# A change to a kernel

A Trainium2 kernel in raw Bass. Each change is traced through the code before it is run; then its result is given, and at the end why.

## The inputs

From the reference program:

~~~python
D_MODEL = 1024
BATCH = 1
SEQ = 1024
DEPTH = 1
CHUNK = 64
D_POOL = D_MODEL // 2
POOL_WINDOWS = (2, 4, 8, 16)
POOL_GROUPS = len(POOL_WINDOWS)
POOL_GC = D_POOL // POOL_GROUPS
D_MLSTM = D_MODEL // 2
N_HEADS = 4
HEAD_DIM = D_MLSTM // N_HEADS
CONV_K = 4
N_GROUPS = 4
EXPERTS_PER_GROUP = 8
N_EXPERTS = N_GROUPS * EXPERTS_PER_GROUP
TOP_K = 2
D_EXPERT = D_MODEL // 2
MOE_BLOCK = 128
EPS = 1e-6
SPLIT_SIZES = (D_POOL, D_MLSTM, D_MLSTM, D_MLSTM, D_MLSTM, N_HEADS, N_HEADS, D_MODEL, D_MODEL)
N_IN = sum(SPLIT_SIZES)
DEPTH_2 = 2
HEAD_DIM_2 = 64
BLOCK = 128
A_HEADS = 8
A_KV_HEADS = 2
A_WINDOW = 128
B_HEADS = 8
B_CONFIGS = ((128, 1), (512, 4), (2048, 16))
NUM_BUCKETS = 32
MAX_DISTANCE = 2048
C_HEADS = 16
C_Q_RANK = 256
C_KV_RANK = 128
C_NOPE = 64
C_ROPE = 32
C_V = 64
ROPE_THETA = 10000.0
A_WIDTH = A_HEADS * HEAD_DIM_2
A_KV_WIDTH = A_KV_HEADS * HEAD_DIM_2
B_WIDTH = B_HEADS * HEAD_DIM_2
AB_WIDTH = A_WIDTH + B_WIDTH
C_WIDTH = C_HEADS * C_V
def setup_inputs(seed=0):
    out = dict(first_inputs(seed))
    for name, value in second_inputs(seed + 1).items():
        if name != "x":
            out[name + "_2"] = value
    return out
def setup_inputs(seed=0):
    import zlib
    import numpy as np
    out = dict(_drawn_inputs(seed))
    spreads = {}
    factors = {'b_rg': 8.0,
     'b_re': 6.155,
     'norm_w_2': 8.0,
     'ab_sinks_2': 64.0,
     'c_q_norm_2': 8.0,
     'c_kv_norm_2': 8.0,
     'final_norm_2': 8.018}
    for name, (base, spread) in spreads.items():
        noise = np.random.default_rng([zlib.crc32(name.encode()), seed]).standard_normal(out[name].shape)
        drawn = base * np.exp(spread * noise) if base else spread * noise
        out[name] = __import__('jax').numpy.asarray(drawn.astype(out[name].dtype))
    for name, factor in factors.items():
        out[name] = (out[name] * factor).astype(out[name].dtype)
    return out
~~~

## The kernel

This version passes the check below. Parts that the changes do not touch are left out, as marked.

~~~python
import math
from contextlib import ExitStack
import numpy as np
import concourse.bass as bass
from concourse import mybir
ALU = mybir.AluOpType
ACT = mybir.ActivationFunctionType
AX = mybir.AxisListType
F32 = mybir.dt.float32
F32R = mybir.dt.float32r
I32 = mybir.dt.int32
P = 128
S = 1024
D = 1024
NT = S // P
KT = D // P
HALF = 512
# ... lines 18 to 44 left out
HD = 64
A_HEADS, A_KV, B_HEADS = 8, 2, 8
# ... lines 47 to 89 left out
class Scope:
# ... lines 91 to 96 left out
    def sb(self, name, shape, dt=F32):
        return self.ctx.enter_context(self.nc.sbuf_tensor(f"{self.tag}_{name}", shape, dt))
    def sem(self, name):
        self.sems.append(self.nc.alloc_semaphore(f"{self.tag}_{name}"))
        return self.sems[-1]
class Chain:
    def __init__(self, engine, sem):
        self.engine, self.sem, self.n = engine, sem, 0
# ... lines 105 to 108 left out
def multiply_split(pe, out, a, b, start, stop):
    pe.matmul(out, a[0], b[0], start=start, stop=False)
    pe.matmul(out, a[0], b[1], start=False, stop=False)
    return pe.matmul(out, a[1], b[0], start=False, stop=stop)
def low_part(dve, low, x, high):
    return dve.tensor_tensor(low, x, high.bitcast(F32), ALU.subtract)
def tiled_rows(ap):
    return ap.rearrange("(k p) n -> p k n", p=P)
def make_constants(nc, K):
    with ExitStack() as ctx:
        sc = Scope(nc, ctx, "const")
# ... lines 120 to 144 left out
def square_sum(act, K, t, scratch, summed):
    act.activation(scratch, K["X"][:, t, :], ACT.Square, accum_out=K["ss"][:, t:t + 1]).then_inc(summed, 1)
def load_x(nc, K, x):
    with ExitStack() as ctx:
        sc = Scope(nc, ctx, "load")
        squares = sc.sb("squares", [P, 2, D])
        loaded = [sc.sem(f"loaded{t}") for t in range(NT)]
        summed = sc.sem("summed")
# ... lines 153 to 166 left out
def norm_transpose(nc, K, g, tag, h_dram=None, halves=None):
    by_row = h_dram is not None
    assert not (by_row and halves is not None)
    X, ps, ident = K["X"], K["ps"], K["ident"]
    hT = K["hT"] if halves is None else None
    with ExitStack() as ctx:
        sc = Scope(nc, ctx, tag)
# ... lines 174 to 252 left out
def mixer_projections(nc, K, M, h, w_in, b_if, conv_q, conv_k, w_pool, pool_scale, invcnt):
    ps = K["ps"]
# ... lines 255 to 257 left out
    with ExitStack() as ctx:
        sc = Scope(nc, ctx, "proj")
        w = nc.alloc_sbuf_tensor_at("proj_w", [P, RING + 2, 2, KT, P], F32R, offset=M["w_at"])
        w_raw = nc.alloc_sbuf_tensor_at("proj_w_raw", [P, RING + 2, 2, KT, P], F32, offset=M["w_at"])
        raw = nc.alloc_sbuf_tensor_at("proj_raw", [P, 2, PAD + S], F32, offset=M["y_at"])
# ... lines 263 to 274 left out
        loaded = [sc.sem(f"w{i}") for i in range(RING + 2)]
        w_high, w_split = sc.sem("w_high"), sc.sem("w_split")
# ... lines 277 to 279 left out
        gate_dve, gate_act, rows = sc.sem("gate_dve"), sc.sem("gate_act"), sc.sem("rows")
# ... lines 281 to 299 left out
        with nc.Block() as block:
# ... lines 301 to 449 left out
            def _(dve):
# ... lines 451 to 488 left out
                G = M["G"]
# ... lines 490 to 501 left out
                for n in range(QK):
# ... lines 503 to 507 left out
                    for i in range(CONV_K):
                        src = raw[:, n % 2, PAD - CONV_K + 1 + i:PAD - CONV_K + 1 + i + S]
# ... lines 510 to 533 left out
    ps, ident = K["ps"], K["ident"]
# ... lines 535 to 538 left out
        sc = Scope(nc, ctx, "ml")
# ... lines 540 to 696 left out
def mixer_merge(nc, K, M, h, w_in, w_br_a, w_br_b, mT, y_dram):
    ps = K["ps"]
    with ExitStack() as ctx:
        sc = Scope(nc, ctx, "merge")
        done = sc.sem("done")
        W = split_weights(sc, 3, P, [16 * (n // 3 + 1) for n in range(2 * KT)], done, [4 * n + 4 for n in range(2 * KT)])
        w, raw = W["w"], W["raw"]
# ... lines 704 to 706 left out
        loaded = [sc.sem(f"wb{i}") for i in range(2)]
# ... lines 708 to 711 left out
        with nc.Block() as block:
# ... lines 713 to 719 left out
                    sp.dma_start(raw[:, n % 3, :, :], tiled_rows(w_in[:, col:col + P])).then_inc(W["loaded"][n % 3], 16)
# ... lines 721 to 733 left out
            def _(pe):
                for j in range(KT):
                    for which in range(2):
# ... lines 737 to 741 left out
                        src = (M["yT"], M["hmT"])[which]
                        for half in range(NH):
                            base = 4 * half
# ... lines 745 to 787 left out
def project_add(nc, K, mT, w_out, tag, x_dram=None, over_x=False):
    X, ps = K["X"], K["ps"]
    N = HALF // 2
    KH = KT // 2
    with ExitStack() as ctx:
        sc = Scope(nc, ctx, tag)
        m = sc.sb("m", [P, 2, KT, S], F32R)
        raw = sc.sb("raw", [P, 2, KH, N])
        w = sc.sb("w", [P, 2, 2, KT, N], F32R)
        loaded = [sc.sem(f"w{i}") for i in range(2)]
        done, out_sem, x_loaded = sc.sem("done"), sc.sem("out"), sc.sem("x_loaded")
        w_high, w_split, m_high, m_split = sc.sem("w_high"), sc.sem("w_split"), sc.sem("m_high"), sc.sem("m_split")
        CHUNKS = D // N
        summed = sc.sem("summed")
        with nc.Block() as block:
            @block.sync
            def _(sp):
                for p in range(2 * CHUNKS):
                    if p >= 2:
                        sp.wait_ge(w_split, p - 1)
                    n, kh = p // 2, p % 2
# ... lines 809 to 873 left out
def norm_rows(nc, K, g, tag, out, last=False):
    X = K["X"]
    with ExitStack() as ctx:
        sc = Scope(nc, ctx, tag)
# ... lines 878 to 880 left out
        g_loaded, summed, var_ready, std_ready, done, chain, stored = [sc.sem(n) for n in
# ... lines 882 to 910 left out
    hT, ps = K["hT"], K["ps"]
    NL = GROUPS + EXPERTS
    with ExitStack() as ctx:
        sc = Scope(nc, ctx, "route")
# ... lines 915 to 927 left out
        both = sc.sb("both", [P, NT, EXPERTS])
# ... lines 929 to 937 left out
        loaded, iotas, chain, logits, ranks, exp_in, exp_out = [sc.sem(n) for n in
            ("loaded", "iotas", "chain", "logits", "ranks", "exp_in", "exp_out")]
# ... lines 940 to 1053 left out
    ps, ident = K["ps"], K["ident"]
# ... lines 1055 to 1057 left out
        sc = Scope(nc, ctx, "moe")
# ... lines 1059 to 1070 left out
        loaded = [sc.sem(f"w{c}") for c in range(CH)]
# ... lines 1072 to 1188 left out
def combine(nc, K, R, y_dram):
    X = K["X"]
    DEPTH = 4
    with ExitStack() as ctx:
        sc = Scope(nc, ctx, "comb")
        yg = sc.sb("yg", [P, DEPTH, D])
        squares = sc.sb("squares", [P, 2, D])
        summed = sc.sem("summed")
        got = [sc.sem(f"got{d}") for d in range(DEPTH)]
        added = sc.sem("added")
# ... lines 1199 to 1223 left out
    return {"raw": sc.sb("raw", [P, 3, KT, width]), "w": sc.sb("w", [P, slots, 2, KT, width], F32R), "slots": slots,
            "loaded": [sc.sem(f"w{i}") for i in range(3)], "high": sc.sem("w_high"), "split": sc.sem("w_split"),
            "used": used, "used_at": used_at, "steps": steps}
# ... lines 1227 to 1240 left out
def part_of(tile, order):
    return tile if tile < QB_TILE else QB_TILE + len(ORDERS) * (tile - QB_TILE) + order
# ... lines 1243 to 1246 left out
def aligned(offset):
    return (offset + 31) // 32 * 32
def ab_projections(nc, K, va, h, oT, w_in, rel_bias, onehot, vb_dram, G_dram, parts):
    ps = K["ps"]
    SLOTS = 4
    AHEAD = 3
    STAGED = 8
    with ExitStack() as ctx:
        sc = Scope(nc, ctx, "abp")
        vs = sc.sb("vs", [P, 2, HALF])
        high = nc.alloc_sbuf_tensor_at("abp_high", [P, STAGED, HALF], F32R, offset=K["X_at"])
# ... lines 1258 to 1266 left out
        high_stored, full_stored = [[sc.sem(f"{n}_stored{i}") for i in range(STAGED)] for n in ("high", "full")]
# ... lines 1268 to 1301 left out
        W = split_weights(sc, SLOTS, P, steps, made, tile_end)
        w, raw = W["w"], W["raw"]
# ... lines 1304 to 1309 left out
        with nc.Block() as block:
# ... lines 1311 to 1319 left out
                            sp.dma_start(raw[:, s, :, j * HD:(j + 1) * HD], tiled_rows(w_in[:, c0:c0 + HD])).then_inc(W["loaded"][s], 16)
                    else:
                        sp.dma_start(raw[:, s, :, :], tiled_rows(w_in[:, col:col + P])).then_inc(W["loaded"][s], 16)
            @block.gpsimd
            def _(pool):
# ... lines 1325 to 1327 left out
                for u, (n, dst) in enumerate(units):
# ... lines 1329 to 1331 left out
                    for which, (made_of, staged, counted, stored) in enumerate(((highs, high, high_made, high_stored), (fulls, full, full_made, full_stored))):
                        for m, (v, c) in enumerate(made_of):
# ... lines 1334 to 1337 left out
                            src = staged[:, m % STAGED, :] if which else staged[:, m % STAGED, :].bitcast(F32)
# ... lines 1339 to 1381 left out
            def _(act):
# ... lines 1383 to 1385 left out
                for u, (n, dst) in enumerate(units):
# ... lines 1387 to 1410 left out
                    elif kind == "vb":
                        if dst >= 2:
                            act.wait_ge(v_stored[dst % 2], 16 * (dst // 2))
                        act.activation(vs[:, dst % 2, :], ps[:, u % 8, :], ACT.Copy).then_inc(evac, 1)
                        act.wait_ge(evac, u + 1 - parts_before[u])
                        act.dma_start(vb_dram[dst * P:(dst + 1) * P, :], vs[:, dst % 2, :]).then_inc(v_stored[dst % 2], 16)
# ... lines 1417 to 1422 left out
            def _(dve):
                dve.memset(rb[BUCKETS:BUCKETS + 1, :], NEG).then_inc(rb_ready, 1)
                split = 0
                for u, (n, dst) in enumerate(units):
# ... lines 1427 to 1429 left out
                    if is_part[u]:
                        for m, (v, c) in enumerate(fulls):
# ... lines 1432 to 1434 left out
                                dve.wait_ge(full_stored[m % STAGED], stores_until(1, m - STAGED))
                            if c == 0:
                                first = m
                                dve.wait_ge(high_made, highs.index((u, 0)) + 1)
                                dve.tensor_copy(full[:, m % STAGED, :], ps[:, u % 8, :]).then_inc(full_made, 1)
# ... lines 1440 to 1446 stand in the diff
    with ExitStack() as ctx:
# ... lines 1448 to 1465 stand in the diff
        junk = sc.sb("junk", [P, 2, 2 * P])
        sk = sc.sb("sk", [A_HEADS, 2])
        sk_loaded, sk_ready, antis, ones_set, sel_set, sel_ready = [sc.sem(n) for n in
            ("sk_loaded", "sk_ready", "antis", "ones_set", "sel_set", "sel_ready")]
        rev_loaded = [sc.sem(f"rev_loaded{i}") for i in range(4)]
        flipped, copied = sc.sem("flipped"), sc.sem("copied")
        p1_loaded = [sc.sem("p1_loaded0"), sc.sem("p1_loaded1")]
        p1_made, p1_taken = sc.sem("p1_made"), sc.sem("p1_taken")
        es_made, es_ready = sc.sem("es_made"), sc.sem("es_ready")
        ring_loaded = [sc.sem(f"ring_loaded{i}") for i in range(RING)]
        vb_loaded = [sc.sem(f"vb_loaded{i}") for i in range(VSETS)]
# ... lines 1477 to 1482 stand in the diff
            first = r * (S // STRIDES[c]) + n * P
            return ap[:, first:first + width]
        def q_place(H):
            return (H % 4, H // 4) if H < A_HEADS else (QB_TILE + (H - A_HEADS) // 2, H % 2)
        def k_place(H):
            return (KA_TILE, H // 4) if H < A_HEADS else (KB_TILE + (H - A_HEADS) // 2, H % 2)
        jobs = [(T1a, T2a, 0, 2 * i, 2 * i) for i in range(4)]
        jobs += [(T1b, T2b, c, A_HEADS + 2 * i, 4 * c + 2 * i) for c in range(2) for i in range(2)]
        jobs += [(T1c, T2c, 2, A_HEADS + 4 * i, 4 * i) for i in range(2)]
        jobs += [(T1a, T2d, c, A_HEADS + 4 + 2 * i, 4 * c + 2 * i) for c in range(2) for i in range(2)]
        G2_JOB = 10
        def table1(H, c):
            if H < A_HEADS:
                return T1a[:, H, :]
# ... lines 1497 to 1507 left out
        items, pairs, pair_end, pair_first = [], [], [], []
# ... lines 1509 to 1530 left out
        for H in range(HEADS_ALL):
# ... lines 1532 to 1537 left out
            groups += [(H, i == 0, i == len(mine) - 1, units) for i, units in enumerate(mine)]
        NG = len(groups)
        last_of = [max(g for g in range(NG) if groups[g][0] == H) for H in range(HEADS_ALL)]
        head_starts = [min(g for g in range(NG) if groups[g][0] == H) for H in range(HEADS_ALL)]
        entries = [(H, c) for H in range(HEADS_ALL) for c in range(1 if H < A_HEADS else 3)]
# ... lines 1543 to 1549 stand in the diff
            s0, s1 = head_starts[H0], last_of[H1 - 1] + 1 - LEAD
            for j, n in enumerate(todo):
                step_items[s0 + j * (s1 - s0) // len(todo)].append(n)
        COPY_LAG, INVERT_LAG, SCALE_LAG = 3, 6, 8
        copy_at = {last_of[H] + COPY_LAG: H for H in range(HEADS_ALL)}
# ... lines 1555 to 1564 stand in the diff
        def offsets(units):
            out, off = [], 0
            for u in units:
                out.append(off)
                off += u[3]
            return out, off
        def p1_slot(n):
            return ps[:, 6 + n % 2, :]
        def span_of(c, r, n):
            k0 = max(n - 1, 0) if c == 0 else 0
            return k0, ((n + 1) * P - k0 * P if c < 2 else P)
# ... lines 1576 to 1581 stand in the diff
                def reversed_strips(j):
                    T1, T2, c, h, slot = jobs[j]
                    if j >= 4:
                        sp.wait_ge(flipped, 2 * (j - 4) + 2)
                    nh, x0 = (4, P) if c == 2 else (2, 0)
                    base = G_dram[h:h + nh, c, x0:x0 + 1]
                    src = bass.AP(tensor=base.tensor, offset=base.offset, ap=[[1, P], [len(DILATIONS) * BAND, nh], [1, HALF // nh]])
                    sp.dma_start(rev[:, j % 4, :].rearrange("p (h j) -> p h j", h=nh), src).then_inc(rev_loaded[j % 4], 16)
                def tiles(e):
                    H, c = entries[e]
# ... lines 1592 to 1594 left out
                    qt, qh = q_place(H)
                    kt, kh = k_place(H)
                    sp.dma_start(kx[0:HD, s, :], parts[part_of(kt, c), 1, kh * HD:(kh + 1) * HD, :]).then_inc(ring_loaded[s], 16)
                    sp.dma_start(qx[0:HD, s, :], parts[part_of(qt, BY_PARITY if H >= A_HEADS and c == 0 else c), 1, qh * HD:(qh + 1) * HD, :]).then_inc(ring_loaded[s], 16)
                def shift_row(e):
                    H, c = entries[e]
                    G, first = (0, 0) if H < A_HEADS else (1, A_HEADS) if H < A_HEADS + 4 else (2, A_HEADS + 4)
                    if G == 0:
                        sp.wait_ge(p1_taken, group_end[G])
                    else:
                        sp.wait_ge(rows_ordered, 3 * (G - 1) + c + 1)
                    src = RR[0:A_HEADS, :] if G == 0 else shifts(G, c)
                    sp.dma_start(qx[HD:HD + 1, e % RING, :], src[H - first:H - first + 1, :].bitcast(F32)).then_inc(ring_loaded[e % RING], 16)
                rows = vb_dram.rearrange("(n p) c -> p n c", p=P)
# ... lines 1609 to 1638 left out
                def inv_load(H):
# ... lines 1640 to 1643 left out
                    sp.dma_start(rc[a:a + HD, :], den_dram[1, H, :].partition_broadcast(HD)).then_inc(inv_in, 16)
# ... lines 1645 to 1654 left out
                for g in range(END):
                    if g in tiles_at:
                        tiles(tiles_at[g])
                    for e in row_at[g] if g < NG else ():
# ... lines 1659 to 1661 left out
                    if g - COPY_LAG in last_of:
                        den_store(last_of.index(g - COPY_LAG))
                    if g - COPY_LAG - 1 in last_of:
                        den_load(last_of.index(g - COPY_LAG - 1))
                    if g - INVERT_LAG in last_of:
# ... lines 1667 to 1692 stand in the diff
                for odd in range(2):
                    half = sel.rearrange("p (i o) n -> p i o n", o=2)[:, :, odd, (1 - odd) * HD:(2 - odd) * HD]
                    pool.affine_select(out=half, in_=half, compare_op=ALU.not_equal, fill=1.0, base=-odd,
                                       pattern=[[-2, 4], [0, HD]], channel_multiplier=1).then_inc(sel_set, 1)
                pool.wait_ge(sel_set, 3)
                pool.memset(kx[HD:HD + 1, :, :], 1.0).then_inc(ones_set, 1)
# ... lines 1699 to 1712 stand in the diff
                        pool.wait_ge(inv_in, 16 * (H + 1))
                        pool.tensor_tensor(cp[rows, H % 2, :], cp[rows, H % 2, :], rc[rows, :], ALU.mult).then_inc(scaled, 1)
                        pool.wait_ge(scaled, H + 1)
                        if H < A_HEADS:
                            pool.tensor_tensor(oT[rows, H // 2, :], oT[rows, H // 2, :], cp[rows, H % 2, :], ALU.mult).then_inc(pooled, 1)
                        else:
                            gated = by_residue(oT[rows, H // 2, :], BY_PARITY)
                            pool.tensor_tensor(gated, gated, residue_runs(cp[rows, H % 2, :], BY_PARITY), ALU.mult).then_inc(pooled, 1)
            @block.tensor
            def _(pe):
                def flip(j):
# ... lines 1724 to 1728 left out
                    pe.matmul(ps[:, b1, :], anti[:, :], rev[:, j % 4, :], start=True, stop=True).then_inc(flipped, 1)
                    for n in range(4):
                        m = n if c == 2 else n ^ 1
                        mm = pe.matmul(ps[:, b2, n * P:(n + 1) * P], rev[:, j % 4, m * P:(m + 1) * P], anti[:, :], start=True, stop=True, skip_group_check=True)
                    mm.then_inc(flipped, 1)
                def maxima_item(n):
                    what, G, H, c, units = items[n]
                    if n >= 2:
                        pe.wait_ge(p1_taken, n - 1)
# ... lines 1738 to 1744 stand in the diff
                        k0, nk = span_of(c, r, i)
                        first_key = r * (S // STRIDES[c]) + k0 * P
                        pe.matmul(p1_slot(n).rearrange("p (a n) -> p a n", a=2)[:, :, 0:nk], block_of(pq[:, k % 2, :], c, r, i),
                                  pk[:, k % 2, :, first_key:first_key + nk], start=True, stop=True, skip_group_check=True).then_inc(p1_made, 1)
                        return
                    pe.wait_ge(p1_taken, units_end[G])
                    heads = A_HEADS if G == 0 else 4
                    for j in range(4):
                        u = 8 * c + 4 * units + j
                        src = mxa[:, u, :] if G == 0 else mxb[:, G - 1, u, :]
                        mm = pe.transpose(p1_slot(n)[0:heads, j * P:(j + 1) * P], src, ident[:, :])
                    mm.then_inc(p1_made, 1)
                def scores(g):
                    H, first, last, units = groups[g]
                    e = entries.index((H, units[0][0]))
# ... lines 1760 to 1764 left out
                    if g >= 2:
                        pe.wait_ge(add_done, g - 1)
# ... lines 1767 to 1775 left out
                def values(g):
# ... lines 1777 to 1817 left out
                    mm.then_inc(v_made, 1)
                pe.wait_ge(antis, 2)
# ... lines 1820 to 1822 left out
                for n in range(group_end[0] + EARLY):
# ... lines 1824 to 1830 left out
                assert nj == len(jobs)
                for g in range(NG + 2):
                    if g < NG:
                        scores(g)
                        for n in step_items[g]:
# ... lines 1836 to 1841 stand in the diff
                for j, job in enumerate(jobs):
                    b1, b2 = (2 * j) % 4, (2 * j + 1) % 4
                    T1, T2, c, h, slot = job
                    nh = 4 if c == 2 else 2
                    if j == G2_JOB:
                        act.wait_ge(p1_taken, group_end[0])
                        act.activation(RF[32:32 + A_HEADS, :], RR[0:A_HEADS, :].bitcast(F32), ACT.Exp, scale=SC_AB, bias=sk[:, 0:1]).then_inc(es_made, 1)
                    for t, (T, b) in enumerate(((T1, b1), (T2, b2))):
                        act.wait_ge(flipped, 2 * j + t + 1)
                        if t == 1 and c == 0 and h >= A_HEADS:
                            act.activation(T[:, slot:slot + nh, :].rearrange("p h (r m) -> p h r m", r=2), ps[:, b, :].rearrange("p (h m r) -> p h r m", h=nh, r=2), ACT.Copy).then_inc(copied, 1)
                        else:
                            act.activation(T[:, slot:slot + nh, :], ps[:, b, :].rearrange("p (h j) -> p h j", h=nh), ACT.Copy).then_inc(copied, 1)
                for g in range(NG + COPY_LAG):
                    if g < NG:
# ... lines 1857 to 1862 stand in the diff
                        if H >= 2:
# ... lines 1864 to 1869 stand in the diff
                    what, G, H, c, v = items[n]
                    dve.wait_ge(p1_made, n + 1)
                    heads = A_HEADS if G == 0 else 4
                    src = p1_slot(n)[0:heads, :]
                    if G == 0:
                        dve.tensor_scalar(RR[0:heads, v * HALF:(v + 1) * HALF], src, -1.0, sk[:, 1:2], ALU.mult, ALU.min).then_inc(p1_taken, 1)
                        return
                    base = 32 * G
                    cur = RF[base:base + heads, :]
                    out = cur
                    if c == 2:
                        b = (96, 0)[G - 1]
                        out = RR[b:b + heads, :]
                        if G == 2 and v == 0:
                            dve.wait_ge(s_made, last_of[A_HEADS - 1] + 1)
# ... lines 1885 to 1890 left out
                    if c:
                        src = src.rearrange("p (r m) -> p r m", r=2 * c)
                    if c == 0:
                        dve.tensor_scalar(view(cur), src, -1.0, None, ALU.mult).then_inc(p1_taken, 1)
                        return
                    dve.wait_ge(p1_taken, n - v)
                    dve.scalar_tensor_tensor(out=view(out), in0=src, scalar=-1.0, in1=view(cur), op0=ALU.mult, op1=ALU.min).then_inc(p1_taken, 1)
# ... lines 1898 to 1904 left out
                def maxima_item(n):
# ... lines 1906 to 1920 left out
                    for j in range(2):
# ... lines 1922 to 1924 left out
                        done = dve.tensor_tensor_reduce(junk[:, j, 0:nk], part, bias, 1.0, NEG / SC_AB, ALU.add, ALU.max, column(G, H[j], unit_of(c, r, i)))
                    done.then_inc(p1_taken, 1)
                def add(g):
# ... lines 1928 to 1943 left out
                    i.then_inc(add_done, 1)
# ... lines 1945 to 1959 left out
                low_part(dve, RR[64:64 + A_HEADS, :], RF[32:32 + A_HEADS, :], RR[32:32 + A_HEADS, :]).then_inc(es_ready, 1)
                for n in range(group_end[0], group_end[0] + EARLY):
                    maxima_item(n)
                for g in range(END):
                    if g < NG:
                        add(g)
                        for n in step_items[g]:
                            maxima_item(n)
                    if g in invert_at:
# ... lines 1969 to 1974 stand in the diff
        sc = Scope(nc, ctx, tag)
        x_stored, done, out_sem = sc.sem("x_stored"), sc.sem("done"), sc.sem("out")
        W = split_weights(sc, 2, P, [16 * (n // 3 + 1) for n in range(KT)], done, [2 * n + 2 for n in range(KT)])
        w, raw = W["w"], W["raw"]
        with nc.Block() as block:
            @block.sync
            def _(sp):
                for j in range(KT):
                    if j >= 3:
                        sp.wait_ge(W["split"], j - 2)
                    sp.dma_start(raw[:, j % 3, :, :], tiled_rows(w_in[:, col + j * P:col + (j + 1) * P])).then_inc(W["loaded"][j % 3], 16)
                for t in range(NT):
                    sp.dma_start(x_dram[t * P:(t + 1) * P, :], K["X"][:, t, :]).then_inc(x_stored, 16)
                sp.wait_ge(x_stored, 16 * NT)
            @block.tensor
            def _(pe):
                for j in range(KT):
                    pe.wait_ge(W["split"], j + 1)
                    for half in range(NH):
# ... lines 1994 to 2000 left out
                        mm.then_inc(done, 1)
# ... lines 2002 to 2014 left out
def latents(nc, K, C, h, w_in, q_norm, kv_norm, positions, inv_freq):
    ps, ident = K["ps"], K["ident"]
    with ExitStack() as ctx:
        sc = Scope(nc, ctx, "lat")
        raw = sc.sb("raw", [P, 2, C_LAT])
# ... lines 2020 to 2029 left out
        loaded, made, copied, summed, var_ready, std_ready, ang_ready, tables, scaled, roped, turned, chain, out_act, out_dve = [sc.sem(n) for n in
            ("loaded", "made", "copied", "summed", "var_ready", "std_ready", "ang_ready", "tables", "scaled", "roped", "turned", "chain", "out_act", "out_dve")]
        cs, sn = C["cos"], C["sin"]
        raw_loaded, w_high, w_split = [sc.sem("raw0"), sc.sem("raw1")], sc.sem("w_high"), sc.sem("w_split")
# ... lines 2034 to 2130 left out
def latent_queries(nc, K, C, w_qb):
    ps, ident = K["ps"], K["ident"]
    W = C_HEADS * C_QK
    with ExitStack() as ctx:
        sc = Scope(nc, ctx, "lq")
# ... lines 2136 to 2138 left out
        loaded, q_made, q_out, v_made, v_out, roped, turned, out_act, out_dve, chain = [sc.sem(n) for n in
# ... lines 2140 to 2222 left out
def latent_attention(nc, K, C, oT):
    ps, ident = K["ps"], K["ident"]
    NU = C_HEADS * NT
    with ExitStack() as ctx:
        sc = Scope(nc, ctx, "lattn")
# ... lines 2228 to 2235 left out
        with nc.Block() as block:
# ... lines 2237 to 2292 left out
            def _(act):
# ... lines 2294 to 2297 left out
                def probabilities(u):
                    w = (u % NT + 1) * P
                    act.wait_ge(m_ready, u + 1)
                    src = ps[:, 2 * (u % 2):2 * (u % 2) + 2, :].rearrange("p a n -> p (a n)")
# ... lines 2302 to 2305 left out
                for u in range(NU):
# ... lines 2307 to 2318 left out
                    for r, (b0, b1) in enumerate(pieces[u], first_piece[u]):
                        act.wait_ge(turned, r + 1)
                        src = ps[:, 4 + r % 2, :].rearrange("p (b t) -> p b t", t=P)
                        act.activation(pT[half][:, b0:b1, (i % 4) * P:(i % 4 + 1) * P], src[:, 0:b1 - b0, :], ACT.Copy).then_inc(pt_out, 1)
            @block.vector
            def _(dve):
                link = Chain(dve, chain)
                def maxima(u):
# ... lines 2327 to 2329 left out
                    src = ps[:, 2 * (u % 2):2 * (u % 2) + 2, :].rearrange("p a n -> p (a n)")
# ... lines 2331 to 2355 left out
def build(nc, A, out, invcnt, onehot, inv_freq):
    with ExitStack() as ctx:
        def sb(name, shape, dt=F32):
            return ctx.enter_context(nc.sbuf_tensor(name, shape, dt))
        ctx.enter_context(nc.allow_non_contiguous_dma(reason="gains and taps of one element a partition"))
        x_at = aligned(nc.sbuf_base)
        K = {
# ... lines 2363 to 2365 left out
            "ps": ctx.enter_context(nc.psum_tensor("ps", [P, 8, HALF], F32)),
# ... lines 2367 to 2371 left out
        with ExitStack() as mctx:
            h = mctx.enter_context(nc.sbuf_tensor("mix_h", [P, 2, KT, S], F32R))
            norm_transpose(nc, K, A["g_mix"][0], "n1", halves=h)
            def msb(name, shape, dt=F32):
                return mctx.enter_context(nc.sbuf_tensor("mix_" + name, shape, dt))
            M = {"y_at": aligned(nc.sbuf_base), "g_head_dram": A["g_head"][0]}
            span = msb("yT", [P, 4 * (PAD + S)])
            M.update({"yT": span[:, 0:4 * S].rearrange("p (g s) -> p g s", s=S), "hmT": msb("hmT", [P, HEADS, S]), "ghead": msb("ghead", [P, HEADS])})
            with ExitStack() as ictx:
                def isb(name, shape, dt=F32):
                    return ictx.enter_context(nc.sbuf_tensor("mixin_" + name, shape, dt))
# ... lines 2383 to 2394 left out
        project_add(nc, K, K["X"], A["w_out"][0], "wout", x_dram=A["x"][0], over_x=True)
        with ExitStack() as ectx:
            def esb(name, shape, dt=F32):
                return ectx.enter_context(nc.sbuf_tensor("routed_" + name, shape, dt))
            h_dram = nc.dram_tensor("h_rows", [S, D], F32).ap()
# ... lines 2400 to 2402 left out
            with nc.sbuf_tensor("hT_moe", [P, KT, S], F32) as hT:
                K["hT"] = hT
                norm_transpose(nc, K, A["g_ffn"][0], "n2", h_dram)
                route(nc, K, R, A["w_rg"][0], A["b_rg"][0], A["w_re"][0], A["b_re"][0], slot_tok)
            experts(nc, K, R, h_dram, y_dram, A["w_e_gate"][0], A["w_e_up"][0], A["w_e_down"][0])
            combine(nc, K, R, y_dram)
        x3_dram = nc.dram_tensor("x3_rows", [S, D], F32).ap()
        norm_rows(nc, K, A["g_final"], "nf", x3_dram)
# ... lines 2411 to 2425 stand in the diff
            oT = cctx.enter_context(nc.sbuf_tensor("c_oT", [P, KT, S], F32))
            with ExitStack() as qctx:
                def qsb(name, shape):
                    return qctx.enter_context(nc.sbuf_tensor("c_" + name, shape, F32))
                C = {"ckvT": qsb("ckvT", [P, S]), "kT": qsb("kT", [C_QK, 2, S]), "wkv": qsb("wkv", [P, C_HEADS * (C_NOPE + C_V)]),
                     "w_kvb": A["c_w_kvb_2"][0], "cos": qsb("cos", [P, NT, ROPE_HALF]), "sin": qsb("sin", [P, NT, ROPE_HALF]),
                     "cqT": qsb("cqT", [P, QR_T, S]),
                     "v": K["X"]}
                with nc.sbuf_tensor("c_h", [P, 2, KT, S], F32R) as h:
                    norm_transpose(nc, K, A["norm_w_2"][1], "n4", halves=h)
                    gate(nc, K, h, oT, w_c, C_LAT, "cz", x4_dram)
                    latents(nc, K, C, h, w_c, A["c_q_norm_2"][0], A["c_kv_norm_2"][0], A["positions_2"][0], inv_freq)
                q = qsb("q", [C_QK, C_HEADS, S])
                C["qT"] = lambda h: q[:, h:, :]
                latent_queries(nc, K, C, A["c_w_qb_2"][0])
                latent_attention(nc, K, C, oT)
# ... lines 2442 to 2447 left out
def kernel(**inputs):
# ... lines 2449 to 2454 left out
    def give(name, a):
        arrays[f"in_{name}_dram"] = a
        return nc.dram_tensor(f"in_{name}_dram", a.shape, _mybir.dt.from_np(a.dtype), kind="ExternalInput").ap()
# ... lines 2458 to 2466 left out
~~~

## The check

Each version is built for the chip and then run in the instruction-level simulator with its race detector on. The run must end, and the outputs must be finite and agree with the reference within bounds. A version can fail by a data race, a semaphore race, a deadlock, NaN or inf, wrong values, a read of memory that it has not written, or a refusal by the build. The simulator fills memory that was never written with NaN and refuses most reads of bytes that still belong to an earlier tile.

## Change 1, to the kernel above

~~~diff
--- before.py
+++ after.py
@@ -1440,7 +1440,85 @@
                             else:
                                 dve.wait_ge(full_made, first + 1)
                                 dve.tensor_copy(residue_runs(full[:, m % STAGED, :], c), by_residue(full[:, first % STAGED, :], c)).then_inc(full_made, 1)
-def ab_attention(nc, K, va, oT, vb_dram, G_dram, parts, den_dram, sinks):
+OUT_N = HALF // 2
+OUT_KH = KT // 2
+OUT_CHUNKS = D // OUT_N
+def output_projection(nc, sc, oT_at, high_at, raw_at, w_at):
+    names = ("w_high", "w_split", "m_high", "m_split", "done", "added", "x_loaded", "summed")
+    O = {n: sc.sem("out_" + n) for n in names}
+    O["loaded"] = [sc.sem(f"out_w{i}") for i in range(2)]
+    O["high"] = [nc.alloc_sbuf_tensor_at(f"{sc.tag}_out_high{k}", [P, S], F32R, offset=high_at[k]) for k in range(KT)]
+    O["low"] = nc.alloc_sbuf_tensor_at(sc.tag + "_out_low", [P, KT, S], F32R, offset=oT_at)
+    O["raw"] = nc.alloc_sbuf_tensor_at(sc.tag + "_out_raw", [P, 2, OUT_KH, OUT_N], F32, offset=raw_at)
+    O["w"] = [nc.alloc_sbuf_tensor_at(f"{sc.tag}_out_w{i}", [P, 2, KT, OUT_N], F32R, offset=w_at[i]) for i in range(2)]
+    return O
+def load_out_weights(sp, O, w_out, p):
+    n, kh = p // 2, p % 2
+    if p >= 2:
+        sp.wait_ge(O["w_split"], p - 1)
+    src = w_out[kh * OUT_KH * P:(kh + 1) * OUT_KH * P, n * OUT_N:(n + 1) * OUT_N]
+    sp.dma_start(O["raw"][:, p % 2, :, :], tiled_rows(src)).then_inc(O["loaded"][p % 2], 16)
+def high_out_weights(act, O, p):
+    n, ks = p // 2, slice((p % 2) * OUT_KH, (p % 2 + 1) * OUT_KH)
+    if n >= 2:
+        act.wait_ge(O["done"], NT * (n - 1))
+    act.wait_ge(O["loaded"][p % 2], 16 * (p // 2 + 1))
+    act.activation(O["w"][n % 2][:, 0, ks, :], O["raw"][:, p % 2, :, :], ACT.Copy).then_inc(O["w_high"], 1)
+def low_out_weights(dve, O, p):
+    n, ks = p // 2, slice((p % 2) * OUT_KH, (p % 2 + 1) * OUT_KH)
+    dve.wait_ge(O["w_high"], p + 1)
+    low_part(dve, O["w"][n % 2][:, 1, ks, :], O["raw"][:, p % 2, :, :], O["w"][n % 2][:, 0, ks, :]).then_inc(O["w_split"], 1)
+def high_out_rows(act, O, oT, k):
+    act.activation(O["high"][k][:, :], oT[:, k, :], ACT.Copy).then_inc(O["m_high"], 1)
+def low_out_rows(dve, O, oT, k):
+    dve.wait_ge(O["m_high"], k + 1)
+    low_part(dve, O["low"][:, k, :], oT[:, k, :], O["high"][k][:, :]).then_inc(O["m_split"], 1)
+def out_bank(ps, u):
+    i = (u + NT) % (2 * NT)
+    return ps[:, i // 2, (i % 2) * OUT_N:(i % 2 + 1) * OUT_N]
+def multiply_out(pe, ps, O):
+    def product(u, k):
+        t, w = u % NT, O["w"][(u // NT) % 2]
+        cols = slice(t * P, (t + 1) * P)
+        return multiply_split(pe, out_bank(ps, u), (O["high"][k][:, cols], O["low"][:, k, cols]), (w[:, 0, k, :], w[:, 1, k, :]), k == 0 and (u >= NT or u % 2 == 0), k == KT - 1 and (u >= NT or u % 2 == 1))
+    pe.wait_ge(O["w_split"], 2)
+    for k in range(KT):
+        pe.wait_ge(O["m_split"], k + 1)
+        for u in range(NT):
+            mm = product(u, k)
+            if k == KT - 1 and u % 2:
+                mm.then_inc(O["done"], 2)
+    for u in range(NT, OUT_CHUNKS * NT):
+        if u % NT == 0:
+            pe.wait_ge(O["w_split"], 2 * (u // NT) + 2)
+        if u >= 2 * NT:
+            pe.wait_ge(O["added"], u - 2 * NT + 1)
+        for k in range(KT):
+            mm = product(u, k)
+        mm.then_inc(O["done"], 1)
+def add_out(dve, K, O):
+    X, ps = K["X"], K["ps"]
+    dve.wait_ge(O["x_loaded"], 16 * NT)
+    for u in range(OUT_CHUNKS * NT):
+        n, t = u // NT, u % NT
+        if t == 0 and n + 2 < OUT_CHUNKS:
+            for p in (2 * n + 4, 2 * n + 5):
+                if n:
+                    low_out_weights(dve, O, p)
+        dve.wait_ge(O["done"], u + 1)
+        cols = slice(n * OUT_N, (n + 1) * OUT_N)
+        dve.tensor_tensor(X[:, t, cols], X[:, t, cols], out_bank(ps, u), ALU.add).then_inc(O["added"], 1)
+        if t == NT - 1 and n == 0:
+            for p in (4, 5):
+                low_out_weights(dve, O, p)
+def square_sums_out(act, K, O):
+    act.wait_ge(O["w_split"], 2 * OUT_CHUNKS)
+    for t in range(NT):
+        act.wait_ge(O["added"], (OUT_CHUNKS - 1) * NT + t + 1)
+        if t >= 2:
+            act.wait_ge(O["summed"], t - 1)
+        square_sum(act, K, t, O["raw"][:, t % 2, :, :].rearrange("p k n -> p (k n)"), O["summed"])
+def ab_attention(nc, K, va, va_at, oT, oT_at, vb_dram, G_dram, parts, den_dram, sinks, w_out, x_dram):
     ps, ident = K["ps"], K["ident"]
     HEADS_ALL = A_HEADS + B_HEADS
     RING, SUMS = 4, 3
@@ -1448,18 +1526,26 @@
         sc = Scope(nc, ctx, "att")
         kx, qx = [nc.alloc_sbuf_tensor_at(f"att_{n}", [P, RING, S], F32, offset=K["X_at"] + i * RING * S * 4) for i, n in enumerate(("kx", "qx"))]
         cp = sc.sb("cp", [P, 2, S])
-        pq, pk = sc.sb("pq", [P, 2, S], F32R), sc.sb("pk", [P, 2, 2, S], F32R)
+        pq_at = aligned(nc.sbuf_base)
+        pq = sc.sb("pq", [P, 2, S], F32R)
+        pk_at = aligned(nc.sbuf_base)
+        pk = sc.sb("pk", [P, 2, 2, S], F32R)
         VSETS = 4
         vb_at = aligned(nc.sbuf_base)
         vb = sc.sb("vb", [P, VSETS, NT, 3 * HD])
         rev_at = vb_at + 2 * NT * 3 * HD * 4
         rev = nc.alloc_sbuf_tensor_at("att_rev", [P, 4, HALF], F32, offset=rev_at)
         anti = nc.alloc_sbuf_tensor_at("att_anti", [P, P], F32, offset=rev_at + 4 * HALF * 4)
-        T1a, T1b, T1c = sc.sb("T1a", [P, 8, 2 * P]), sc.sb("T1b", [P, 8, 2 * P]), sc.sb("T1c", [P, B_HEADS, P])
+        T1_at = aligned(nc.sbuf_base)
+        T1a, T1b = sc.sb("T1a", [P, 8, 2 * P]), sc.sb("T1b", [P, 8, 2 * P])
+        T1c_at = aligned(nc.sbuf_base)
+        T1c = sc.sb("T1c", [P, B_HEADS, P])
+        T2_at = aligned(nc.sbuf_base)
         T2a, T2b, T2d, T2c = sc.sb("T2a", [P, 8, 2 * P]), sc.sb("T2b", [P, 8, 2 * P]), sc.sb("T2d", [P, 8, 2 * P]), sc.sb("T2c", [P, B_HEADS, P])
         sT = sc.sb("sT", [P, SUMS, HALF])
         mxa, mxb = sc.sb("mxa", [P, 8, A_HEADS]), sc.sb("mxb", [P, 2, 24, 4])
         RR, RF = sc.sb("RR", [P, S], F32R), sc.sb("RF", [P, S])
+        selden_at = aligned(nc.sbuf_base)
         selden = sc.sb("selden", [P, A_HEADS, P], F32R)
         rc = nc.alloc_sbuf_tensor_at("att_rc", [P, S], F32, offset=K["sel_at"])
         rt = sc.sb("rt", [P, 2, NT])
@@ -1477,6 +1563,8 @@
         rows_ordered, pk_zero = sc.sem("rows_ordered"), sc.sem("pk_zero")
         s_made, add_done, e_done, v_made, copied_out, den_out, den_in, inverted, inv_out, inv_in, scaled, pooled = [sc.sem(n) for n in
             ("s_made", "add_done", "e_done", "v_made", "copied_out", "den_out", "den_in", "inverted", "inv_out", "inv_in", "scaled", "pooled")]
+        row_bytes = S * 4
+        O = output_projection(nc, sc, oT_at, [va_at, va_at + row_bytes] + [T2_at + i * row_bytes for i in range(4)] + [T1c_at, selden_at], pq_at, [pk_at, T1_at])
         def strided(ap, c):
             return ap.rearrange("p (m r) -> p r m", r=STRIDES[c])
         def block_of(ap, c, r, n, width=P):
@@ -1543,7 +1631,7 @@
         def config_end(H, c):
             return max(g for g in range(NG) if groups[g][0] == H and groups[g][3][0][0] == c) + 1
         entry_end = [config_end(H, c) for H, c in entries]
-        EARLY, LEAD = 16, 6
+        EARLY, LEAD, ROWS_LEAD = 16, 6, 4
         step_items = [[] for g in range(NG)]
         for G, H0, H1, skip in ((1, 0, 8, EARLY), (2, 8, 12, 0)):
             todo = list(range(group_end[G - 1] + skip, group_end[G]))
@@ -1555,10 +1643,15 @@
         invert_at = {last_of[H] + INVERT_LAG: H for H in range(HEADS_ALL)}
         scale_at = {last_of[H] + SCALE_LAG: H for H in range(HEADS_ALL)}
         END = NG + SCALE_LAG
+        LAST_QUAD = head_starts[A_HEADS + 4]
+        out_loads_at = {LAST_QUAD + 3 * p: p for p in range(4)}
+        out_weights_at = {LAST_QUAD + 4 + 3 * p: p for p in range(4)}
+        out_rows_at = {LAST_QUAD + 15 + 2 * k: k for k in range(6)}
+        out_rows_at[last_of[A_HEADS + 5] + SCALE_LAG + 4] = 6
         tiles_at = {entry_end[e - RING]: e for e in range(RING, len(entries))}
         row_at = [[] for g in range(NG)]
         for e in range(RING, len(entries)):
-            group_start = head_starts[A_HEADS + 4 * ((entries[e][0] - A_HEADS) // 4)] if entries[e][0] >= A_HEADS else 0
+            group_start = head_starts[A_HEADS + 4 * ((entries[e][0] - A_HEADS) // 4)] - ROWS_LEAD if entries[e][0] >= A_HEADS else 0
             row_at[max(entry_end[e - RING], group_start)].append(e)
         VALUE_SETS = 12
         values_at = {config_end(A_HEADS + 2 * ((m - VSETS) // 3) + 1, (m - VSETS) % 3) + 2: m for m in range(VSETS, VALUE_SETS)}
@@ -1576,6 +1669,21 @@
         def shifts(G, c):
             tile, b = {(1, 0): (RF, 32), (1, 1): (RF, 0), (1, 2): (RF, 96), (2, 0): (RF, 64), (2, 1): (RR, 64), (2, 2): (RR, 32)}[G, c]
             return tile[b:b + 4, :]
+        def keys_loaded(k):
+            return not 2 <= k < 4
+        POOL_PAIRS = 8
+        p1_loaded_late = [sc.sem("p1_loaded_late0"), sc.sem("p1_loaded_late1")]
+        def pair_loaded(k):
+            return (p1_loaded if k < POOL_PAIRS else p1_loaded_late)[k % 2]
+        def load_pair(engine, k):
+            if k >= 2:
+                engine.wait_ge(p1_taken, pair_end[k - 2])
+            H, c = pairs[k]
+            engine.dma_start(pq[:, k % 2, :].bitcast(F32), parts[part_of(q_place(H)[0], c), 0, :, :]).then_inc(pair_loaded(k), 16)
+            if keys_loaded(k):
+                for j in range(2):
+                    rows = slice(j * HD, (j + 1) * HD)
+                    engine.dma_start(pk[rows, k % 2, j, :].bitcast(F32), parts[part_of(k_place(H)[0], c), 0, rows, :]).then_inc(pair_loaded(k), 16)
         with nc.Block() as block:
             @block.sync
             def _(sp):
@@ -1667,26 +1775,28 @@
                         inv_store(last_of.index(g - INVERT_LAG))
                     if g - INVERT_LAG - 1 in last_of:
                         inv_load(last_of.index(g - INVERT_LAG - 1))
+                    if g in out_loads_at:
+                        sp.wait_ge(p1_taken, len(items))
+                        load_out_weights(sp, O, w_out, out_loads_at[g])
+                for t in range(NT):
+                    sp.dma_start(K["X"][:, t, :], x_dram[t * P:(t + 1) * P, :]).then_inc(O["x_loaded"], 16)
+                for p in range(4, 2 * OUT_CHUNKS):
+                    load_out_weights(sp, O, w_out, p)
+                sp.wait_ge(O["x_loaded"], 16 * NT)
             @block.gpsimd
             def _(pool):
-                def load_pair(k):
-                    if k >= 2:
-                        pool.wait_ge(p1_taken, pair_end[k - 2])
-                    H, c = pairs[k]
-                    pool.dma_start(pq[:, k % 2, :].bitcast(F32), parts[part_of(q_place(H)[0], c), 0, :, :]).then_inc(p1_loaded[k % 2], 16)
-                    for j in range(2):
-                        rows = slice(j * HD, (j + 1) * HD)
-                        pool.dma_start(pk[rows, k % 2, j, :].bitcast(F32), parts[part_of(k_place(H)[0], c), 0, rows, :]).then_inc(p1_loaded[k % 2], 16)
-                load_pair(0)
-                load_pair(1)
+                pool.memset(anti[:, :], 0.0).then_inc(antis, 1)
+                pool.wait_ge(antis, 1)
+                pool.affine_select(out=anti[:, :], in_=anti[:, :], compare_op=ALU.not_equal, fill=1.0, base=1 - P,
+                                   pattern=[[1, P]], channel_multiplier=1).then_inc(antis, 1)
+                load_pair(pool, 0)
+                pool.wait_ge(antis, 2)
                 for b in range(2):
                     for j in range(2):
                         pool.memset(pk[(1 - j) * HD:(2 - j) * HD, b, j, :].bitcast(F32), 0.0).then_inc(pk_zero, 1)
                         pool.wait_ge(pk_zero, 2 * b + j + 1)
-                pool.memset(anti[:, :], 0.0).then_inc(antis, 1)
-                pool.wait_ge(antis, 1)
-                pool.affine_select(out=anti[:, :], in_=anti[:, :], compare_op=ALU.not_equal, fill=1.0, base=1 - P,
-                                   pattern=[[1, P]], channel_multiplier=1).then_inc(antis, 1)
+                    if b == 0:
+                        load_pair(pool, 1)
                 sel = rc[0:A_HEADS, :].rearrange("p (h n) -> p h n", n=P)
                 pool.memset(sel, 0.0).then_inc(sel_set, 1)
                 pool.wait_ge(sel_set, 1)
@@ -1699,14 +1809,11 @@
                 pool.wait_ge(ones_set, 1)
                 pool.memset(vb[:, 0:2, :, HD:2 * HD], 1.0).then_inc(ones_set, 1)
                 for k in range(2, 7):
-                    load_pair(k)
+                    load_pair(pool, k)
                 pool.wait_ge(flipped, 2 * len(jobs))
                 pool.memset(vb[:, 2:4, :, HD:2 * HD], 1.0).then_inc(ones_set, 1)
-                load_pair(7)
+                load_pair(pool, 7)
                 for g in range(END + 1):
-                    for n in step_items[g] if g < NG else ():
-                        if n + 1 in pair_end[6:-2]:
-                            load_pair(pair_end.index(n + 1) + 2)
                     if g in scale_at:
                         H = scale_at[g]
                         rows = slice((H % 2) * HD, (H % 2 + 1) * HD)
@@ -1738,7 +1845,7 @@
                     if what == "two":
                         k = max(j for j in range(len(pair_first)) if pair_first[j] <= n)
                         if n == pair_first[k]:
-                            pe.wait_ge(p1_loaded[k % 2], 48 * (k // 2 + 1))
+                            pe.wait_ge(pair_loaded(k), 16 * sum(3 if keys_loaded(j) else 1 for j in range(k % 2 if k < POOL_PAIRS else POOL_PAIRS + k % 2, k + 1, 2)))
                         if n == 0:
                             pe.wait_ge(pk_zero, 4)
                         r, i = units
@@ -1836,6 +1943,9 @@
                             maxima_item(n)
                     if g >= 2:
                         values(g - 2)
+                pe.wait_ge(add_done, NG)
+                pe.wait_ge(copied_out, HEADS_ALL - 2)
+                multiply_out(pe, ps, O)
             @block.scalar
             def _(act):
                 act.dma_start(sk[:, 0:1], sinks.rearrange("(h a) -> h a", a=1)).then_inc(sk_loaded, 16)
@@ -1857,6 +1967,18 @@
                         offs, total = offsets(groups[g][3])
                         act.wait_ge(add_done, g + 1)
                         act.activation(sT[:, g % SUMS, 0:total], sT[:, g % SUMS, 0:total], ACT.Exp, scale=SC_AB).then_inc(e_done, 1)
+                    for n in step_items[g - 1] if 1 <= g <= NG else ():
+                        if n + 1 in pair_end[6:-2]:
+                            load_pair(act, pair_end.index(n + 1) + 2)
+                    if g in out_weights_at:
+                        high_out_weights(act, O, out_weights_at[g])
+                    if g in out_rows_at:
+                        k = out_rows_at[g]
+                        act.wait_ge(pooled, 2 * k + 2)
+                        act.wait_ge(v_made, last_of[A_HEADS - 1] + 1)
+                        act.wait_ge(add_done, last_of[A_HEADS + 3] + 1)
+                        act.wait_ge(p1_taken, len(items))
+                        high_out_rows(act, O, oT, k)
                     if g in copy_at:
                         H = copy_at[g]
                         act.wait_ge(v_made, last_of[H] + 1)
@@ -1864,6 +1986,11 @@
                             act.wait_ge(pooled, H - 1)
                         acc = 2 * (H % 2)
                         act.activation(cp[:, H % 2, :].rearrange("p (b n) -> p b n", b=2), ps[:, acc:acc + 2, :], ACT.Copy).then_inc(copied_out, 1)
+                act.wait_ge(pooled, HEADS_ALL)
+                high_out_rows(act, O, oT, KT - 1)
+                for p in range(4, 2 * OUT_CHUNKS):
+                    high_out_weights(act, O, p)
+                square_sums_out(act, K, O)
             @block.vector
             def _(dve):
                 def rows_item(n):
@@ -1969,6 +2096,12 @@
                         H = invert_at[g]
                         dve.wait_ge(den_in, 16 * (H + 1))
                         dve.reciprocal(rt[:, H % 2, :], rt[:, H % 2, :]).then_inc(inverted, 1)
+                    if g in out_weights_at:
+                        low_out_weights(dve, O, out_weights_at[g])
+                    if g in out_rows_at:
+                        low_out_rows(dve, O, oT, out_rows_at[g])
+                low_out_rows(dve, O, oT, KT - 1)
+                add_out(dve, K, O)
 def gate(nc, K, h, oT, w_in, col, tag, x_dram):
     ps = K["ps"]
     with ExitStack() as ctx:
@@ -2411,15 +2544,16 @@
         with ExitStack() as actx:
             vb_dram = nc.dram_tensor("vb_rows", [S, B_WIDTH], F32).ap()
             G_dram = nc.dram_tensor("bias_strips", [A_HEADS + B_HEADS, len(DILATIONS), BAND], F32).ap()
+            oT_at = aligned(nc.sbuf_base)
             oT = actx.enter_context(nc.sbuf_tensor("ab_oT", [P, KT, S], F32))
+            va_at = aligned(nc.sbuf_base)
             parts = nc.dram_tensor("qk_parts", [QK_PARTS, 2, P, S], F32).ap()
             den_dram = nc.dram_tensor("den_rows", [2, A_HEADS + B_HEADS, S], F32).ap()
             va = actx.enter_context(nc.sbuf_tensor("ab_va", [P, NT, 5, HD], F32))
             with nc.sbuf_tensor("ab_h", [P, 2, KT, S], F32R) as h:
                 norm_transpose(nc, K, A["norm_w_2"][0], "n3", halves=h)
                 ab_projections(nc, K, va, h, oT, A["ab_w_in_2"][0], A["rel_bias_2"], onehot, vb_dram, G_dram, parts)
-            ab_attention(nc, K, va, oT, vb_dram, G_dram, parts, den_dram, A["ab_sinks_2"][0])
-            project_add(nc, K, oT, A["ab_w_out_2"][0], "abo", x_dram=x3_dram)
+            ab_attention(nc, K, va, va_at, oT, oT_at, vb_dram, G_dram, parts, den_dram, A["ab_sinks_2"][0], A["ab_w_out_2"][0], x3_dram)
         with ExitStack() as cctx:
             x4_dram = nc.dram_tensor("x4_rows", [S, D], F32).ap()
             w_c = A["c_w_in_2"][0]
~~~

### Trace

1. The hunks in order.
   - New helpers cover the output projection: weights, row halves, `out_bank`, `multiply_out`, `add_out` and the square sums.
   - `ab_attention` takes `va_at`, `oT_at`, `w_out` and `x_dram`. Offsets are recorded for pq, pk, T1, T1c, T2 and selden, and `O` places tensors on them.
   - `ROWS_LEAD` = 4 moves shift rows earlier, and three schedules are added around `LAST_QUAD`.
   - `load_pair` serves two engines. It has new `p1_loaded_late` semaphores and skips keys for pairs 2 and 3.
   - SP gains weight and X loads. GpSimd's prologue is reordered and loses the pair loads of the main loop.
   - The PE wait count changes and `multiply_out` is added. ACT and DVE gain the matching work.
   - The separate `project_add(..., "abo")` call goes.

2. Sizes of the aliases.
   - `O["raw"]` is 2·4·256·4 = 8 KiB, and pq is 8 KiB.
   - Each `O["w"]` is 2·8·256·4 = 16 KiB. pk is 16 KiB, and T1a+T1b is 8+8 KiB.
   - Each high row is 4 KiB. Two fit in va (10 KiB), four cover T2a+T2b (16 KiB), one fits T1c (4 KiB) and one fits selden (4 KiB).
   - `low` is 32 KiB, exactly oT. No alias runs into T2d or T2c.

3. Are pq and pk still live when overwritten? SP does `sp.wait_ge(p1_taken, len(items))` before each early load, so every maximum has been taken and PE's reads are over. ACT writes w0 and w1 only after `O["loaded"]`, which follows that wait. T1a to T1c serve the maxima tables, so the same count frees them; the omitted lines of `table1` are not judged.

4. High rows.
   - k=0,1 lie on va, and ACT waits `v_made` for `last_of[7]+1`.
   - k=2..5 lie on T2a/T2b, whose jobs belong to heads 0..11. ACT waits `add_done` for `last_of[11]+1`, and heads 12..15 use T2d.
   - k=7 lies on selden and is written after `act.wait_ge(pooled, HEADS_ALL)`, which follows the last head's copy and so the last values matmul.

5. Is oT finished when row k is split? Row k holds heads 2k and 2k+1, and ACT waits `pooled >= 2k+2`. DVE then waits `m_high >= k+1` and subtracts in place at identical addresses, after ACT's read. PE waits `m_split >= k+1`, which carries both halves.

6. Can the schedule lock?
   - k=5 comes at LAST_QUAD+25 and needs pooled 12. Head 11 is scaled at LAST_QUAD+7.
   - k=6 comes at `last_of[13]+12`. Head 13 is inverted at +6, loaded back at +7 and scaled at +8.
   - ACT's range ends at NG+2. Heads 14 and 15 have nine groups each (1024 columns for c=2 alone need two, c=0 takes four and c=1 three), so the step exists and lies beyond LAST_QUAD+25.
   - In one step ACT's high part follows exp(g), which needs add(g). DVE's low part follows add(g). No cycle.

7. Weight pipeline, four chunks, p=0..7.
   - SP for p=2 waits w_split 1 at LAST_QUAD+6; DVE makes it at +4. p=3 waits 2 at +9; it is made at +7.
   - After the loop, p=4 waits 3 and p=5 waits 4, both already met.
   - ACT for p=4 waits `done >= 8`, reached when phase one ends (four increments of 2). DVE splits 4 and 5 after eight adds, releasing SP's p=6 (w_split 5).
   - ACT for p=6 waits done 16. PE reaches u=15 with no wait on `added`, so DVE's split of 6 and 7 before reading u=8 completes.
   - u=16 waits w_split 6 and added 1; u=24 waits w_split 8 and added 9. All are reachable.

8. Accumulation flags, phase one. u=0 maps to i=8, bank 4 left; u=1 to bank 4 right; u=7 to bank 7 right. Only even u carries start at k=0, clearing the bank's bits once, and odd u finds clear bits and overwrites. This is the one-`first_mm` idiom the Trainium skill's PSUM page allows for disjoint columns. `done` rises by 2 only after the odd unit, so DVE never reads a bank PE is still filling here.

9. Phase two. u=8 is bank 0 left, u=9 bank 0 right. The start at u=9 clears bits, not data, and u=8 is complete, so values stand. Is bank 0 free of accumulators? `copied_out >= 14` alone does not cover heads 14 and 15. The m_split 8 wait of phase one does, through pooled 16.

10. Does DVE share a bank with PE in phase two? `done` reaches 9 after u=8, so DVE may read bank 0 left while PE writes bank 0 right. Likewise u=16 writes bank 4 left after added 1, while u=1 in bank 4 right may still be unread. Bytes never overlap: u=16 waits for u=0's read, u=17 for u=1's. The PSUM page calls such same-bank access a hardware collision. Whether this check's detector works by bank or by byte the printed lines do not show, and the body of `project_add`, also with 256-column units, is left out. This stays open as the main risk.

11. Pair loads.
   - Queries of head k and head k+4 share tile k, and all four A pairs share KA_TILE. Pair 2 can reuse slot 0's keys from pair 0, and pair 3 slot 1's from pair 1.
   - Counts: k=0 48; k=2 64; k=4 112; k=6 160; k=8 48 on the late semaphore; k=10 96. Each matches the DMAs issued.
   - Pair 10 waits `pair_end[8]`, so its increments follow PE's wait for pair 8.
   - ACT loads at iteration g for items of step g-1, after exp(g). PE's scores(g) and DVE's add(g) do not need the new pair, as pair k-1's items lie between. No deadlock.

12. GpSimd prologue. Pair 0's key DMA writes rows j of plane j; the memsets write the other rows. `pk_zero` 4 and `antis` 2 still guard PE.

13. Shift rows. `- ROWS_LEAD` puts the SP wait at head start −4, while the items finish by about start −6. `max(entry_end[...])` keeps the slot free. The lines raising `rows_ordered` are left out.

14. X reload. kx and qx live in X. SP reaches the load after storing and loading the last head's inverse, which depends on its copy and so on the last scores. DVE waits `x_loaded` 128. The square sums wait added 24+t+1 and w_split 8 before reusing raw.

15. Weighing: waits, counts and aliases close. The riskiest new byte access is `low` over oT, closed by `dve.wait_ge(O["m_high"], k + 1)`. What remains is the half-bank sharing of step 10, which would be a data race if judged by bank. The forecast is that the version passes, with that as the chief doubt.

Verdict before the run: it passes the check (chance of passing: 69 in 100).

### Result

The version failed with a data race.

~~~text
PsumBankConflict: PSUM bank conflict (core 0): DVE READ(ps) and the earlier PE WRITE(ps) both use PSUM bank 4, partitions 0-31, and nothing orders them: the earlier instruction is PE instruction #8972 and engine DVE is only synchronized with PE instructions through #8953.
Prior Instruction I-11521 :  PE Matmult out=[dt.float32@ps_set+2304:[[4096, 128], [1, 256]]] in=[dt.float32r@att_out_w0_9240_set+1536:[[4096, 128], [1, 256]], dt.float32r@att_out_high6_9236_set+128:[[1024, 128], [1, 128]]] start_tensor_calc=False stop_tensor_calc=False tile_size=(128, 128) tile_position=(0, 0) 
Current Instruction I-13309 : DVE TensorTensor wait:S[att_out_done]>=17 out=[dt.float32@X_set+512:[[8192, 128], [1, 256]]] in=[dt.float32@X_set+512:[[8192, 128], [1, 256]], dt.float32@ps_set+2048:[[4096, 128], [1, 256]]] op=AluOpType.add  update:S[att_out_added]++1
~~~

## Trying a fix

Step 10: DVE's `att_out_done>=17` reads u=16 at ps_set+2048, ordered through #8953; PE's #8972 writes u=17 at ps_set+2304, also bank 4. The slip recurs at u=24 against u=9's read. Both handoffs must cover whole banks: publish `done` and await `added` in pairs.

~~~diff
--- before.py
+++ after.py
@@ -1492,9 +1492,10 @@
         if u % NT == 0:
             pe.wait_ge(O["w_split"], 2 * (u // NT) + 2)
-        if u >= 2 * NT:
-            pe.wait_ge(O["added"], u - 2 * NT + 1)
+        if u >= 2 * NT and u % 2 == 0:
+            pe.wait_ge(O["added"], u - 2 * NT + 2)
         for k in range(KT):
             mm = product(u, k)
-        mm.then_inc(O["done"], 1)
+        if u % 2:
+            mm.then_inc(O["done"], 2)
 def add_out(dve, K, O):
     X, ps = K["X"], K["ps"]
~~~

`done` now goes from 16 to 18 after u=17, so the wait for 17 covers both halves of bank 4. u=24 waits for added 10, after both reads of bank 0. Totals stay 32, and ACT's thresholds 8 and 16 fall on pair ends. DVE can reach every awaited add, so no cycle appears. The remaining risk is a later fault in the last chunks or the square sums, hidden by this stop. Chance of passing: 87 in 100.

The patched version passed the check.

The pass confirms that the check finds no unordered bank access left; the patched version was not run on a chip. The patch cures the fault. DVE's add of an even unit no longer overlaps PE's next unit, and PE starts u=24, 26, 28 and 30 only after both old halves are read; no run tested the change to the `added` wait alone. "Both handoffs must cover whole banks" holds for this half-bank layout. A bank per unit would also keep neighbours apart, but not in phase one as it stands: it keeps eight units open at once and would then need all eight banks, while banks 0 to 3 may still hold the accumulators of heads 14 and 15.

## Why change 1 failed

The deciding rule is in the check's message and the Trainium skill's PSUM page: accesses by two engines are kept apart by bank and quadrant, not by bytes. Before the change the products ran in the separate `project_add` call, whose matching lines are left out, so what ordered them there is not shown.

The page measures TensorE writes colliding with VectorE reads at disjoint columns, with error 1004 and wrong data, so on a chip the same is to be expected if the two overlap in time (not run).

The trace in hindsight. Step 10 reached the right mechanism but left it open: "Whether this check's detector works by bank or by byte the printed lines do not show". The PSUM page states the rule by bank and quadrant. That was reason to treat an unordered access to a shared bank as a fault, and step 15 was false both in saying that the waits close and in forecasting a pass.

Both of step 10's examples were also wrong. Reading u=8 follows DVE's splits of p=6 and 7, and ACT makes those high parts only after `done` reaches 16, so PE is past u=9 by then. Writing u=16 waits for `w_split` 6, which DVE reaches only after its adds of units 0 to 7. Step 7 held most of these numbers, but step 10 did not use them.

The unprotected places come later. At n=2 the condition `n + 2 < OUT_CHUNKS` is false, so no split delays the read of u=16. In the other direction u=24 waited for `added` 9, while u=9 in the same bank might be unread; no run shows that pair. Both are ordered in the patched version.

To carry over. When a change packs two units' outputs into one PSUM bank, check each unit's read against the neighbour's write by bank and quadrant, both for the handoff to the reader and for the reuse of the bank, following the waits chunk by chunk, since a wait that orders an early chunk may be absent in the last ones.
